# A change to a kernel

A Trainium2 kernel in Tile for eight cores. Each change is traced through the code before it is run; then its result is given, and at the end why.

## The inputs

From the reference program:

~~~python
D_MODEL = 2048
BATCH = 1
SEQ = 512
DEPTH = 1
HEAD_DIM = 64
A_Q_HEADS = 16
A_KV_HEADS = 4
A_GROUP = A_Q_HEADS // A_KV_HEADS
WINDOW = 128
B_HEADS = 16
BLOCK = 128
D_FF = ((8 * D_MODEL // 3 + 255) // 256) * 256
EPS = 1e-6
A_Q_W = A_Q_HEADS * HEAD_DIM
A_KV_W = A_KV_HEADS * HEAD_DIM
B_W = B_HEADS * HEAD_DIM
IN_SPLITS = (A_Q_W, A_KV_W, A_KV_W, B_W, B_W, B_W, D_MODEL, D_MODEL)
IN_WIDTH = sum(IN_SPLITS)
IN_OFFSETS = tuple(int(o) for o in np.cumsum(IN_SPLITS)[:-1])
kernel_name = "hybrid_swa_sink_stickbreaking_gated"
_drawn_inputs = setup_float32
def setup_float32(seed: int = 0) -> dict:
    key = jax.random.key(0)
    ks = jax.random.split(key, 12)
    f32 = jnp.float32
    def w(k, shape, fan_in):
        return jax.random.normal(k, shape, f32) * (fan_in ** -0.5)
    def gain(k, shape):
        return 1.0 + 0.02 * jax.random.normal(k, shape, f32)
    return {
        "x": jax.random.normal(ks[0], (BATCH, SEQ, D_MODEL), f32),
        "norm_mix_g": gain(ks[1], (DEPTH, D_MODEL)),
        "w_in": w(ks[2], (DEPTH, D_MODEL, IN_WIDTH), D_MODEL),
        "sink_logits": 0.5 * jax.random.normal(ks[3], (DEPTH, A_Q_HEADS), f32),
        "w_branch_a": w(ks[4], (DEPTH, A_Q_W, D_MODEL), A_Q_W),
        "w_branch_b": w(ks[5], (DEPTH, B_W, D_MODEL), B_W),
        "w_out": w(ks[6], (DEPTH, D_MODEL, D_MODEL), D_MODEL),
        "norm_ffn_g": gain(ks[7], (DEPTH, D_MODEL)),
        "w_ffn_in": w(ks[8], (DEPTH, D_MODEL, 2 * D_FF), D_MODEL),
        "w_ffn_down": w(ks[9], (DEPTH, D_FF, D_MODEL), D_FF),
        "norm_final_g": gain(ks[10], (D_MODEL,)),
    }
def setup_float32(seed=0):
    import zlib
    import numpy as np
    out = dict(_drawn_inputs(seed))
    spreads = {}
    factors = {'norm_mix_g': 5.139, 'sink_logits': 16.011, 'norm_ffn_g': 4.046, 'norm_final_g': 8.205}
    for name, (base, spread) in spreads.items():
        noise = np.random.default_rng([zlib.crc32(name.encode()), seed]).standard_normal(out[name].shape)
        drawn = base * np.exp(spread * noise) if base else spread * noise
        out[name] = __import__('jax').numpy.asarray(drawn.astype(out[name].dtype))
    for name, factor in factors.items():
        out[name] = (out[name] * factor).astype(out[name].dtype)
    return out
def setup_inputs():
    return {k: jnp.asarray(v).astype(jnp.bfloat16) for k, v in setup_float32(0).items()}
~~~

## The kernel

This version passes the check below.

~~~python
import numpy as np
from concourse import bass, mybir
BF = mybir.dt.bfloat16
F16 = mybir.dt.float16
F32 = mybir.dt.float32
F32R = mybir.dt.float32r
ACTF = mybir.ActivationFunctionType
ALU = mybir.AluOpType
AX = mybir.AxisListType
PSUM = bass.MemoryType.PSUM
EIGHT = ("core_a", "core_b", "hbm")
D = 2048
KT = 16
S = 512
CH = 256
NEG = -1.0e30
EPS = 1e-6
def input_shard_spec():
    return {
        "x": (None, None, EIGHT),
        "norm_mix_g": (None, EIGHT),
        "sink_logits": (None, EIGHT),
        "w_branch_a": (None, None, EIGHT),
        "w_branch_b": (None, None, EIGHT),
        "w_out": (None, None, EIGHT),
        "norm_ffn_g": (None, EIGHT),
        "w_ffn_down": (None, None, EIGHT),
        "norm_final_g": (EIGHT,),
    }
def _bias_table():
    q = np.arange(128)[:, None]
    k = np.arange(256)[None, :]
    dist = 128 + q - k
    valid = (dist >= 0) & (dist < 128)
    tab = np.empty((8, 128, 2, 256), np.float32)
    for c in range(8):
        for h in range(2):
            slope = 2.0 ** (-8.0 * (2 * c + h + 1) / 16)
            tab[c, :, h, :] = np.where(valid, -slope * dist, NEG)
    return tab.reshape(8 * 128, 512)
def kernel(tc, ins, outs):
    nc = tc.nc
    out = outs[0]
    G = [list(range(8))]
    import contextlib
    es = contextlib.ExitStack()
    with es:
        P = lambda name, **kw: es.enter_context(tc.tile_pool(name=name, **kw))
        cst = P("cst", bufs=1)
        wts = P("wts", bufs=1)
        big = P("big", bufs=1)
        reg = P("reg", bufs=1)
        mgp = P("mgp", bufs=1)
        wk = P("wk", bufs=2)
        ps_mm = P("ps_mm", bufs=2, space=PSUM)
        ps_z = P("ps_z", bufs=4, space=PSUM)
        ps_pt = P("ps_pt", bufs=1, space=PSUM)
        ps_o = P("ps_o", bufs=1, space=PSUM)
        es.enter_context(tc.manual_schedule())
        def ld(dst, src):
            nc.sync.dma_start(out=dst, in_=src)
        xown = cst.tile([128, 4, 256], BF, name="xown")
        xr = ins["x"][0].rearrange("(t p) c -> p t c", p=128)
        apid = nc.scalar.partition_id()
        ld(xown[:, 0:2, :], xr[:, 0:2, :])
        gmb = cst.tile([128, 2], BF, name="gmb")
        ld(gmb[:], ins["norm_mix_g"][0].rearrange("(t p) -> p t", p=128))
        ld(xown[:, 2:4, :], xr[:, 2:4, :])
        ahalf = apid // 2
        pid = nc.sync.partition_id()
        half_pid = pid // 2
        identb = cst.tile([128, 128], BF, name="identb")
        nc.gpsimd.memset(identb[:], 0.0)
        nc.gpsimd.affine_select(
            out=identb[:], in_=identb[:], compare_op=ALU.not_equal, fill=1.0, base=0,
            pattern=[[-1, 128]], channel_multiplier=1,
        )
        ones = cst.tile([128, 128], BF, name="ones")
        nc.vector.memset(ones[:], 1.0)
        nones = cst.tile([128, 128], F16, name="nones")
        nc.vector.memset(nones[:], -1.0)
        mhalf = cst.tile([128, 4], F32, name="mhalf")
        nc.vector.memset(mhalf[:], -0.5)
        qp = {b: cst.tile([128, S], F16, name=f"qp{b}") for b in "AB"}
        vA = cst.tile([128, 4, 64], BF, name="vA")
        vB = cst.tile([128, 4, 128], BF, name="vB")
        w_in = ins["w_in"][0]
        def wcols(c0, n):
            return w_in[:, bass.ds(c0, n)].rearrange("(k p) c -> p k c", p=128)
        wq = {}
        for nm, o, n in (("qB", 0, 128), ("kB", 4096, 128), ("v", 8192, 192), ("qA", 14336, 128)):
            wq[nm] = reg.tile([128, KT, n], BF, name="w" + nm, offset=o)
        wg = [reg.tile([128, KT, 256], BF, name=f"wg{b}", offset=22528 + 8192 * b) for b in range(2)]
        def ghalf(pid_, t):
            return w_in[:, bass.ds(pid_ * 256 + 4608, 256)].rearrange("(r t p) c -> t p r c", t=2, p=128)[t]
        nc.scalar.dma_start(out=wg[0][:, 0:KT:2, :], in_=ghalf(apid, 0))
        nc.scalar.preload_act_table_set("natural_log_exp_and_others")
        def warm(n):
            wm = ps_o.tile([128, 512], F32, name="o")
            for _ in range(n):
                nc.tensor.matmul(
                    wm[:], lhsT=ones[:], rhs=ones[:].unsqueeze(1).broadcast_to([128, 4, 128]), start=True, stop=True
                )
        XS = 2.0 ** -6
        gms = cst.tile([128, 2], F32, name="gms")
        nc.vector.tensor_scalar_mul(gms[:], gmb[:], XS)
        hm = {(t, c): cst.tile([128, CH], F16, name=f"hm{t}{c}") for t, c in ((0, 0), (0, 1), (1, 1))}
        hms = cst.tile([128, CH // 2 + 4], F32, name="hm10")
        hm[1, 0] = hms[:, 0:CH // 2].bitcast(F16)
        ssx = hms[:, CH // 2:CH // 2 + 4]
        hT = {
            (t, c): reg.tile([128, 8, CH], F16, name=f"hT{t}{c}", offset=38912 + 8192 * t + 4096 * c)
            for t, c in ((0, 0), (0, 1), (1, 1))
        }
        hTs = cst.tile([128, 8, CH // 2 + 4], F32, name="hT10")
        hT[1, 0] = hTs[:, :, 0:CH // 2].bitcast(F16)
        ssxa = hTs[:, :, CH // 2:CH // 2 + 4]
        warm(4)
        xps = {}
        for c in range(2):
            for t in range(2):
                tp = ps_z.tile([128, CH], BF, name="z")
                for o in range(2):
                    nc.tensor.transpose(
                        tp[:, o * 128:(o + 1) * 128], xown[:, 2 * c + o, t * 128:(t + 1) * 128], identb[:]
                    )
                xps[t, c] = tp
                if t == 0:
                    nc.vector.tensor_scalar_mul(hm[0, c][:], tp[:], gms[:, 0:1])
                    if c == 1:
                        nc.vector.memset(wg[0][:, 1, 0:2], 0.0)
                elif c == 0:
                    nc.scalar.activation(hm[1, 0], tp[:], ACTF.Copy, scale=gms[:, 1:2])
        warm(6)
        xT = cst.tile([128, 2, S], BF, name="xT")
        junk = wts.tile([128, 4, 256], BF, name="jx", offset=16384)
        for i in range(4):
            if i < 2:
                nc.scalar.activation(junk[:, i, :], xown[:, i, :], ACTF.Square, accum_out=ssx[:, i:i + 1])
            else:
                nc.vector.scalar_tensor_tensor(
                    out=junk[:, i, :], in0=xown[:, i, :], scalar=1.0, in1=xown[:, i, :],
                    op0=ALU.mult, op1=ALU.mult, accum_out=ssx[:, i:i + 1],
                )
        for t, c in xps:
            nc.scalar.copy(xT[:, t, c * CH:(c + 1) * CH], xps[t, c][:])
        nc.scalar.activation(hm[1, 1][:], xps[1, 1][:], ACTF.Copy, scale=gms[:, 1:2])
        def bcast(dst, src, pat):
            sm = sems.pop(0)
            inc = cc.remote_dma_broadcast_einops(dst, src, remote_sem=sm, repeat=pat)
            cc.wait_inc(sm, inc, acquire=[dst])
        def hold(tile_):
            nc.gpsimd.memset(tile_, 0.0)
        shared = [hT[0, 0][:], hT[0, 1][:], hTs[:], hT[1, 1][:]]
        with tc.collective(replica_groups=G, shared_outs=shared, sems=4) as cc:
            sems = list(cc.sems)
            bcast(hT[0, 0][:], hm[0, 0][:], "R p f -> S p R f")
            bcast(hT[0, 1][:], hm[0, 1][:], "R p f -> S p R f")
            bcast(hTs[:], hms[:], "R p f -> S p R f")
            hold(wg[0][:, 11, 0:2])
            ntri = cst.tile([128, 128], F16, name="ntri")
            nc.gpsimd.affine_select(
                out=ntri[:], in_=nones[:], compare_op=ALU.is_ge, fill=0.0, base=0,
                pattern=[[-1, 128]], channel_multiplier=1,
            )
            maskB = cst.tile([128, 128], BF, name="maskB")
            nc.gpsimd.memset(maskB[:], 0.0)
            nc.gpsimd.affine_select(
                out=maskB[:], in_=maskB[:], compare_op=ALU.is_gt, fill=NEG, base=0,
                pattern=[[1, 128]], channel_multiplier=-1,
            )
            bcast(hT[1, 1][:], hm[1, 1][:], "R p f -> S p R f")
            hold(wq["qA"][:, 0, 0:2])
        ident16 = cst.tile([128, 128], F16, name="ident16")
        nc.vector.tensor_copy(ident16[:], identb[:])
        def wcols_t(c0, n, t):
            return w_in[:, bass.ds(c0, n)].rearrange("(r t p) c -> t p r c", t=2, p=128)[t]
        for a, b in ((0, 5), (5, 8)):
            ld(wg[0][:, 2 * a + 1:2 * b:2, :], ghalf(pid, 1)[:, a:b])
        for t in range(2):
            ld(wq["qA"][:, t::2, :], wcols_t(pid * 128, 128, t))
        ld(wq["v"][:, :, 0:64], wcols((pid % 2) * 256 + half_pid * 64 + 1024, 64))
        for t in range(2):
            ld(wq["v"][:, t::2, 64:192], wcols_t(pid * 128 + 3584, 128, t))
        ld(wq["qB"][:], wcols(pid * 128 + 1536, 128))
        ld(wq["kB"][:], wcols(pid * 128 + 2560, 128))
        bias = cst.tile([128, 2, 256], F32, name="bias")
        btab = nc.inline_tensor(_bias_table(), name="btab")
        ld(bias[:], btab[bass.ds(pid * 128, 128), :].rearrange("p (h k) -> p h k", h=2))
        sink = cst.tile([128, 2], BF, name="sink")
        ld(sink[:], ins["sink_logits"][0].partition_broadcast(128))
        gff = cst.tile([128, 2], BF, name="gff")
        ld(gff[:], ins["norm_ffn_g"][0].rearrange("(t p) -> p t", p=128))
        gfin = cst.tile([128, 256], BF, name="gfin")
        ld(gfin[:], ins["norm_final_g"][:].partition_broadcast(128))
        negsink = cst.tile([128, 2, 2], F32, name="negsink")
        sinkf = cst.tile([128, 2, 2], F32, name="sinkf")
        gfff = cst.tile([128, 2], F32, name="gfff")
        xTg = reg.tile([128, 2, S], F32, name="xTg", offset=47104)
        inv4 = cst.tile([128, 4], F32, name="inv4")
        epsx = cst.tile([128, 1], F32, name="epsx")
        nc.vector.memset(epsx[:], EPS * XS * XS)
        invx = cst.tile([128, S], F32, name="invx")
        def rms_x():
            ms = wk.tile([128, 4], F32, name="ms")
            nc.vector.tensor_reduce(out=ms[:], in_=ssxa.rearrange("p r o -> p o r"), axis=AX.X, op=ALU.add)
            nc.scalar.activation(inv4[:], ms[:], ACTF.Ln, scale=XS * XS / D, bias=epsx[:])
            nc.scalar.activation(inv4[:], inv4[:], ACTF.Exp, scale=-0.5)
            inv_diag(inv4, inv4d)
        inv4d = reg.tile([128, 4, 128], F32R, name="inv4d", offset=47104)
        onesr = cst.tile([128, 128], F32R, name="onesr")
        nc.vector.tensor_copy(onesr[:], ones[:])
        def inv_diag(inv, dg):
            for o in range(inv.shape[1]):
                nc.vector.tensor_scalar_mul(dg[:, o, :], identb[:], inv[:, o:o + 1])
        def inv_spread(dg, ib):
            nc.tensor.matmul(ib[:], lhsT=onesr[:], rhs=dg[:].rearrange("p o q -> p (o q)"), start=True, stop=True)
        def rms_spread():
            ib = ps_z.tile([128, S], F32, name="z")
            inv_spread(inv4d, ib)
            nc.scalar.copy(invx[:], ib[:])
        kT = {b: cst.tile([128, S], F16, name=f"kT{b}") for b in "AB"}
        KS = [(t, r) for t in range(2) for r in range(8)]
        def mm_kb(acc, w, col, lo, hi):
            for n in range(lo, hi):
                t, r = KS[n]
                for c in range(2):
                    nc.tensor.matmul(
                        acc[:, c * CH:(c + 1) * CH], lhsT=w[:, 2 * r + t, col:col + 128], rhs=hT[t, c][:, r, :],
                        start=n == 0 and c == 0, stop=n == KT - 1 and c == 1,
                    )
                yield 0.262
        def q_evac(b, acc):
            nc.vector.scalar_tensor_tensor(
                out=qp[b][:], in0=acc[:], scalar=0.125, in1=invx[:], op0=ALU.mult, op1=ALU.mult,
            )
        def run(it):
            for _ in it:
                pass
        OTm = {(b, c): cst.tile([128, CH], BF, name=f"OTm{b}{c}") for b in "AB" for c in range(2)}
        OT = {}
        for b, c in OTm:
            OT[b, c] = (big if b == "A" else reg).tile(
                [128, 8, CH], BF, name=f"OT{b}{c}", offset=c * 4096 + (22528 if b == "B" else 0)
            )
        sg = [cst.tile([128, 4, CH], F16, name=f"sg{c}") for c in range(2)]
        def filler():
            for t in range(2):
                acc = ps_mm.tile([128, S], F32, name="mm")
                yield from mm_kb(acc, wg[1], t * 128, 0, 16)
                g_evac(1, t, acc)
        kvm = cst.tile([128, 4, 64], F16, name="kvm")
        kvall = big.tile([128, 8, 4, 64], F16, name="kvall", offset=0)
        kdup = cst.tile([128, 4, 128], F16, name="kdup")
        def project_v():
            for i0 in range(2):
                va = ps_mm.tile([128, 2, 192], F32, name="mm")
                for t in range(2):
                    for o in range(2):
                        for r in range(8):
                            nc.tensor.matmul(
                                va[:, o, :], lhsT=hT[t, i0][:, r, o * 128:(o + 1) * 128], rhs=wq["v"][:, 2 * r + t, :],
                                start=t == o == r == 0, stop=t == 1 and o == 1 and r == 7,
                            )
                for o in range(2):
                    i = 2 * i0 + o
                    nc.scalar.activation(kvm[:, i, :], va[:, o, 0:64], ACTF.Copy, scale=inv4[:, i:i + 1])
                for o in range(2):
                    i = 2 * i0 + o
                    nc.vector.tensor_scalar_mul(vB[:, i, :], va[:, o, 64:192], inv4[:, i:i + 1])
        def k_pick():
            for d in range(2):
                nc.scalar.copy(
                    kdup[:, :, 64 * d:64 * d + 64], kvall[:, bass.ds(ahalf * 2, 1), :, :].rearrange("p o i z -> p (o i) z")
                )
        def v_pick():
            nc.scalar.copy(vA[:], kvall[:, bass.ds(ahalf * 2 + 1, 1), :, :].rearrange("p o i z -> p (o i) z"))
        def kA_tr():
            tp = ps_pt.tile([128, 4, 128], F16, name="pt")
            for i in range(4):
                nc.tensor.transpose(tp[:, i, :], kdup[:, i, :], ident16[:])
            nc.scalar.copy(kT["A"][:], tp[:].rearrange("p i t -> p (i t)"))
        def g_evac(b, t, acc):
            for c in range(2):
                nc.vector.tensor_tensor(
                    out=sg[c][:, 2 * b + t, :], in0=acc[:, c * CH:(c + 1) * CH], in1=invx[:, c * CH:(c + 1) * CH],
                    op=ALU.mult,
                )
        FL = filler()
        spent = [0.0]
        def fill(us):
            end = spent[0] + us
            while spent[0] < end:
                v = next(FL, None)
                if v is None:
                    return
                spent[0] += v
        accg = [ps_mm.tile([128, S], F32, name="mm") for _ in range(2)]
        def mm_quarter(m, t, c, rs=range(8)):
            for r in rs:
                nc.tensor.matmul(
                    accg[m][:, c * CH:(c + 1) * CH], lhsT=wg[0][:, 2 * r + t, m * 128:(m + 1) * 128],
                    rhs=hT[t, c][:, r, :], start=t == 0 and c == 0 and r == 0, stop=t == 1 and c == 1 and r == 7,
                )
        for c in range(2):
            for m in range(2):
                mm_quarter(m, 0, c)
        for rs in (range(5), range(5, 8)):
            for m in range(2):
                mm_quarter(m, 1, 0, rs)
        rms_x()
        for m in range(2):
            mm_quarter(m, 1, 1)
        rms_spread()
        for m in range(2):
            g_evac(0, m, accg[m])
        acc = ps_z.tile([128, S], F32, name="z")
        run(mm_kb(acc, wq["qA"], 0, 0, 16))
        q_evac("A", acc)
        project_v()
        with tc.collective(replica_groups=G, shared_outs=[kvall[:]], sems=1, stream="kv") as cc:
            sems = list(cc.sems)
            bcast(kvall[:], kvm[:], "R p i z -> S p R i z")
            hold(wg[1][:, 0, 0:2])
        ld(wg[1][:], wcols(pid * 256 + 6656, 256))
        wbr = [reg.tile([128, 8, 256], BF, name=f"wbr{b}", offset=55296 + 4096 * b) for b in range(2)]
        ld(wbr[0][:], ins["w_branch_a"][0].rearrange("(k p) c -> p k c", p=128))
        ld(wbr[1][:], ins["w_branch_b"][0].rearrange("(k p) c -> p k c", p=128))
        wo = reg.tile([128, KT, 256], BF, name="wo", offset=63488)
        ld(wo[:], ins["w_out"][0].rearrange("(k p) c -> p k c", p=128))
        wfa = wts.tile([128, KT, 2, 256], BF, name="wfa", offset=0)
        wfb = wts.tile([128, KT, 896], BF, name="wfb", offset=16384)
        w_ff = ins["w_ffn_in"][0]
        def fcols(c0, n):
            return w_ff[:, bass.ds(c0, n)].rearrange("(k p) c -> p k c", p=128)
        for g in range(2):
            ld(wfa[:, :, g, :], fcols(pid * 704 + 5632 * g, 256))
        nc.vector.tensor_scalar_mul(negsink[:], sink[:].unsqueeze(1).broadcast_to([128, 2, 2]), -1.0)
        nc.vector.tensor_copy(sinkf[:], sink[:].unsqueeze(1).broadcast_to([128, 2, 2]))
        nc.vector.tensor_copy(gfff[:], gff[:])
        for t in range(2):
            nc.vector.tensor_scalar_mul(xTg[:, t, :], xT[:, t, :], gfff[:, t:t + 1])
        GR = [[3, 2], [1], [0]]
        units = [(h, g) for g in range(3) for h in range(2)]
        zt, segs_of, sp_of, a_of = {}, {}, {}, {}
        for u in units:
            segs, w = [], 0
            for kb in GR[u[1]]:
                segs.append((kb, w))
                w += S - 128 * kb
            segs_of[u] = (segs, w)
        Lt = {}
        def b_mask(*gs):
            for g in gs:
                for h in range(2):
                    zt[h, g] = ps_z.tile([128, S], F32, name="z")
                    for kb, o in segs_of[h, g][0]:
                        nc.tensor.matmul(
                            zt[h, g][:, o:o + 128], lhsT=identb[:], rhs=maskB[:], start=o == 0, stop=kb == GR[g][-1]
                        )
        def b_z(*gs):
            for g in gs:
                for kb, o in segs_of[0, g][0]:
                    for h in range(2):
                        hr = slice(64 * h, 64 * h + 64)
                        nc.tensor.matmul(
                            zt[h, g][:, o:o + S - 128 * kb], lhsT=kT["B"][hr, kb * 128:(kb + 1) * 128],
                            rhs=qp["B"][hr, kb * 128:S], start=False, stop=True, skip_group_check=True,
                        )
                for h in range(2):
                    u = h, g
                    n, w = units.index(u) % 4, segs_of[u][1]
                    Lt[u] = big.tile([128, S], F32, name=f"L{n}", offset=8192 + 2048 * n)
                    nc.vector.tensor_scalar_min(Lt[u][:, 0:w], zt[u][:, 0:w], 30.0)
        def b_log(*us):
            for u in us:
                L, w = Lt[u], segs_of[u][1]
                nc.scalar.activation(L[:, 0:w], L[:, 0:w], ACTF.Exp)
            for u in us:
                L, w = Lt[u], segs_of[u][1]
                nc.scalar.activation(L[:, 0:w], L[:, 0:w], ACTF.Ln, bias=1.0)
        def b_sp(u):
            h, g = u
            segs, w = segs_of[u]
            sp = mgp.tile([128, S], F16, name=f"sp{h}{g}", offset=1024 * (3 * h + g))
            nc.vector.tensor_tensor(out=sp[:, 0:w], in0=zt[u][:, 0:w], in1=Lt[u][:, 0:w], op=ALU.max)
            for kb, o in segs:
                sp_of[h, kb] = (sp, o)
                if kb == 3:
                    suf[h, 3] = [(sp, o, 128)]
        suf = {}
        def b_suffix(h, kb):
            e = nc.gpsimd if kb == 2 else nc.vector
            sp, o = sp_of[h, kb]
            sf = mgp.tile([128, 256], F16, name=f"sf{h}{kb}", offset=12288 + 512 * (2 * h + kb - 1))
            for n, (s2, o2, w) in enumerate(suf[h, kb + 1]):
                e.tensor_tensor(
                    out=sf[:, 128 * n:128 * n + w], in0=sp[:, o + 128 * n + 128:o + 128 * n + 128 + w],
                    in1=s2[:, o2:o2 + w], op=ALU.add,
                )
            suf[h, kb] = [(sp, o, 128), (sf, 0, S - 128 * kb - 128)]
        def b_back(u):
            h, g = u
            segs, w = segs_of[u]
            z = zt[u]
            for kb, o in segs:
                sp, so = sp_of[h, kb]
                n = S - 128 * kb
                end = kb == segs[-1][0]
                nc.tensor.matmul(
                    z[:, o:o + n], lhsT=ntri[:], rhs=sp[:, so:so + n], start=False, stop=end and kb == 3,
                    skip_group_check=True,
                )
                off = o + 128
                for s2, o2, n2 in suf[h, kb + 1] if kb < 3 else ():
                    nc.tensor.matmul(
                        z[:, off:off + n2], lhsT=nones[:], rhs=s2[:, o2:o2 + n2], start=False,
                        stop=end and off + n2 == o + n, skip_group_check=True,
                    )
                    off += n2
            a = mgp.tile([128, S], BF, name=f"a{h}{g}", offset=1024 * (6 + 3 * h + g))
            nc.scalar.activation(a[:, 0:w], z[:, 0:w], ACTF.Exp)
            for kb, o in segs:
                a_of[h, kb] = (a, o)
        def b_out():
            ob = ps_o.tile([128, S], F32, name="o")
            seq = sorted(a_of, key=lambda t: (t[1], t[0]))
            for n, (h, kb) in enumerate(seq):
                a, o = a_of[h, kb]
                nc.tensor.matmul(
                    ob[64 * h:64 * h + 64, kb * 128:S], lhsT=vB[:, kb, h * 64:h * 64 + 64], rhs=a[:, o:o + S - 128 * kb],
                    start=n < 2, stop=n >= len(seq) - 2,
                )
            return ob
        ast = {}
        def a_score(pr):
            scs = [ps_z.tile([128, 2, 256], F32, name="z") for _ in range(2)]
            for o in range(2):
                i = 2 * pr + o
                ks = 128 if i == 0 else 0
                for h in range(2):
                    hr = slice(64 * h, 64 * h + 64)
                    nc.tensor.matmul(
                        scs[h][:, o, ks:256], lhsT=qp["A"][hr, i * 128:i * 128 + 128],
                        rhs=kT["A"][hr, 128 * (i - 1) + ks:128 * (i + 1)], start=True, stop=True,
                    )
            for o in range(2):
                i = 2 * pr + o
                ks = 128 if i == 0 else 0
                sb = reg.tile([128, 2, 256], F32, name=f"sb{i}", offset=22528 + 2048 * i)
                for h in range(2):
                    nc.vector.tensor_tensor_reduce(
                        sb[:, h, ks:256], scs[h][:, o, ks:256], bias[:, h, ks:256], scale=-1.0,
                        scalar=negsink[:, 0, h:h + 1], op0=ALU.add, op1=ALU.min, accum_out=nm4[pr][:, o, h:h + 1],
                    )
                ast[i] = [ks, sb]
        nm4 = [cst.tile([128, 2, 2], F32, name=f"nm4{pr}") for pr in range(2)]
        es4 = [cst.tile([128, 2, 2], F32, name=f"es4{pr}") for pr in range(2)]
        l4 = [cst.tile([128, 2, 2], F32, name=f"l4{pr}") for pr in range(2)]
        def a_exp(pr):
            nm, es_, l = nm4[pr], es4[pr], l4[pr]
            nc.vector.tensor_tensor(out=es_[:], in0=sinkf[:], in1=nm[:], op=ALU.add)
            for o in range(2):
                i = 2 * pr + o
                ks, sb = ast[i]
                p = reg.tile([128, 2, 256], F16, name=f"p{i}", offset=14336 + 1024 * i)
                for h in range(2):
                    nc.scalar.activation(
                        p[:, h, ks:256], sb[:, h, ks:256], ACTF.Exp, scale=-1.0, bias=nm[:, o, h:h + 1],
                        accum_out=l[:, o, h:h + 1]
                    )
                ast[i] = [ks, p]
            nc.scalar.activation(es_[:], es_[:], ACTF.Exp)
        def a_norm(pr):
            es_, l = es4[pr], l4[pr]
            nc.vector.tensor_tensor(out=l[:], in0=l[:], in1=es_[:], op=ALU.add)
            nc.vector.reciprocal(l[:], l[:])
            for o in range(2):
                i = 2 * pr + o
                dg = reg.tile([128, 2, 128], F16, name=f"dg{i}", offset=20480 + 512 * i)
                for h in range(2):
                    (nc.gpsimd if o else nc.vector).tensor_scalar_mul(dg[:, h, :], ident16[:], l[:, o, h:h + 1])
                ast[i].append(dg)
        def a_tr(i):
            ks, p, dg = ast[i]
            pt_ps = ps_pt.tile([128, 2, 2, 128], F32, name="pt")
            b0 = ks // 128
            for h in range(2):
                for kb in range(b0, 2):
                    nc.tensor.matmul(
                        pt_ps[:, h, kb, :], lhsT=p[:, h, kb * 128:(kb + 1) * 128], rhs=dg[:, h, :], start=True, stop=True
                    )
            pt = wk.tile([128, 2, 2, 128], BF, name="ptsb")
            nc.scalar.copy(pt[:, :, b0:2, :], pt_ps[:, :, b0:2, :])
            ast[i] = pt
        def a_out(c):
            oa = ps_o.tile([128, 2, 128], F32, name="o")
            seq = [(o, h, kb) for o in range(2) for kb in range(2) for h in range(2) if c or o or kb]
            for n, (o, h, kb) in enumerate(seq):
                i = 2 * c + o
                first = kb == 0 or i == 0
                nc.tensor.matmul(
                    oa[64 * h:64 * h + 64, o, :], lhsT=vA[:, i - 1 + kb, :], rhs=ast[i][:, h, kb, :],
                    start=first, stop=kb == 1,
                )
            nc.vector.tensor_copy(OTm["A", c][:], oa[:].rearrange("p o q -> p (o q)"))
        u = units
        MGm = [[cst.tile([128, CH], BF, name=f"MGm{c}{t}") for t in range(2)] for c in range(2)]
        MG = [[mgp.tile([128, 8, CH], BF, name=f"MG{c}{t}", offset=8192 * c + 4096 * t) for t in range(2)] for c in range(2)]
        accq = ps_o.tile([128, S], F32, name="o")
        run(mm_kb(accq, wq["qB"], 0, 0, 14))
        k_pick()
        kA_tr()
        v_pick()
        run(mm_kb(accq, wq["qB"], 0, 14, 16))
        acck = ps_mm.tile([128, S], F32, name="mm")
        run(mm_kb(acck, wq["kB"], 0, 0, 1))
        a_score(0)
        a_exp(0)
        a_score(1)
        a_exp(1)
        a_norm(0)
        q_evac("B", accq)
        run(mm_kb(acck, wq["kB"], 0, 1, 14))
        b_mask(0, 1)
        run(mm_kb(acck, wq["kB"], 0, 14, 16))
        a_tr(0)
        nc.vector.tensor_tensor(out=kT["B"][:], in0=acck[:], in1=invx[:], op=ALU.mult)
        a_norm(1)
        fill(1.0)
        a_tr(1)
        b_z(0, 1)
        b_log((0, 0), (1, 0))
        a_out(0)
        with tc.collective(replica_groups=G, shared_outs=[OT["A", c][:] for c in range(2)], sems=2, stream="otA") as cc:
            sems = list(cc.sems)
            bcast(OT["A", 0][:], OTm["A", 0][:], "R p f -> S p R f")
            fill(0.6)
            a_tr(2)
            b_sp(u[0])
            b_sp(u[1])
            for h in range(2):
                b_suffix(h, 2)
            fill(1.2)
            a_tr(3)
            b_log(u[2])
            fill(0.3)
            b_back(u[0])
            b_back(u[1])
            a_out(1)
            bcast(OT["A", 1][:], OTm["A", 1][:], "R p f -> S p R f")
            hold(wfb[:, 0, 0:2])
            ld(wfb[:, 0:8, 0:448], fcols(pid * 704 + 256, 448)[:, 0:8])
        b_log(u[3])
        b_sp(u[2])
        fill(0.8)
        b_mask(2)
        b_z(2)
        b_sp(u[3])
        b_log(u[4], u[5])
        fill(0.8)
        b_back(u[2])
        fill(0.3)
        b_back(u[3])
        for h in range(2):
            b_suffix(h, 1)
        b_sp(u[4])
        b_sp(u[5])
        fill(0.8)
        b_back(u[4])
        b_back(u[5])
        fill(0.5)
        ob = b_out()
        with tc.collective(replica_groups=G, shared_outs=[OT["B", c][:] for c in range(2)], sems=2, stream="otB") as cc:
            sems = list(cc.sems)
            for c in range(2):
                nc.vector.tensor_copy(OTm["B", c][:], ob[:, c * CH:(c + 1) * CH])
                bcast(OT["B", c][:], OTm["B", c][:], "R p f -> S p R f")
            fill(1000)
            for c in range(2):
                for t in range(2):
                    nc.scalar.activation(sg[c][:, t::2, :], sg[c][:, t::2, :], ACTF.Sigmoid)
        shared = [m[:] for mm in MG for m in mm]
        with tc.collective(replica_groups=G, shared_outs=shared, sems=4, stream="mg") as cc:
            sems = list(cc.sems)
            def br_mm(acc, c, t, bi):
                for r in range(8):
                    nc.tensor.matmul(
                        acc[:, bi, :], lhsT=wbr[bi][:, r, t * 128:(t + 1) * 128], rhs=OT["AB"[bi], c][:, r, :],
                        start=r == 0, stop=r == 7,
                    )
            def br_merge(acc, c, t):
                m1 = wk.tile([128, 2, CH], F32, name="m1")
                nc.vector.tensor_tensor(out=m1[:], in0=acc[:], in1=sg[c][:, t::2, :], op=ALU.mult)
                nc.vector.tensor_tensor(out=MGm[c][t][:], in0=m1[:, 0, :], in1=m1[:, 1, :], op=ALU.add)
                bcast(MG[c][t][:], MGm[c][t][:], "R p f -> S p R f")
            for c in range(2):
                accs = [ps_mm.tile([128, 2, CH], F32, name="mm") for _ in range(2)]
                if c == 0:
                    br_mm(accs[0], c, 0, 0)
                    br_mm(accs[1], c, 1, 0)
                for t in range(2):
                    if c:
                        br_mm(accs[t], c, t, 0)
                    br_mm(accs[t], c, t, 1)
                    br_merge(accs[t], c, t)
        H2m = [[cst.tile([128, CH], BF, name=f"H2m{c}{t}") for t in range(2)] for c in range(2)]
        H2 = [[big.tile([128, 8, CH], BF, name=f"H2{c}{t}", offset=c * 8192 + t * 4096) for t in range(2)] for c in range(2)]
        x2b = [cst.tile([128, 2, CH], BF, name=f"x2b{c}") for c in range(2)]
        x2t = [cst.tile([128, 2 - c, 256], BF, name=f"x2t{c}") for c in range(2)]
        ssm = [cst.tile([128, 2], F32, name=f"ssm{c}") for c in range(2)]
        ssa = [cst.tile([128, 8, 2], F32, name=f"ssa{c}") for c in range(2)]
        act = {
            (c, j): reg.tile([128, 8, CH], BF, name=f"act{c}{j}", offset=22528 + (6 * c + j) * 4096)
            for c in range(2) for j in range(6)
        }
        ym = [cst.tile([128, 256], BF, name=f"ym{t}") for t in range(4)]
        ssy = [cst.tile([128, 2], F32, name=f"ssy{t}") for t in range(4)]
        ssya = [cst.tile([128, 8, 2], F32, name=f"ssya{t}") for t in range(4)]
        HALVES = [[(0, 256)]] * 3 + [[(0, 192), (192, 256)]]
        epst = cst.tile([128, 1], F32, name="epst")
        nc.vector.memset(epst[:], EPS)
        ya = [mgp.tile([128, 8, 256], BF, name=f"ya{t}", offset=4096 * t) for t in range(4)]
        wd = reg.tile([128, 8, 5, 256], BF, name="wd", offset=0)
        wdh = reg.tile([128, 4, 256], BF, name="wdh", offset=20480)
        wdn = ins["w_ffn_down"][0]
        wdr = wdn.rearrange("(r f) c -> r f c", r=8)
        wdp = wdn.rearrange("(i o f) c -> o f i c", i=4, o=2)
        shared = [*(h[:] for hh in H2 for h in hh), ssa[0][:]]
        with tc.collective(replica_groups=G, shared_outs=shared, sems=5, stream="late") as cc:
            sems = list(cc.sems)
            sqs = {}
            def out_tile(c, t):
                acc = ps_mm.tile([128, CH], F32, name="mm")
                for n, (tk, r) in enumerate(KS):
                    nc.tensor.matmul(
                        acc[:], lhsT=wo[:, 2 * r + tk, t * 128:(t + 1) * 128], rhs=MG[c][tk][:, r, :],
                        start=n == 0, stop=n == KT - 1,
                    )
                xc = xT[:, t, c * CH:(c + 1) * CH]
                nc.vector.scalar_tensor_tensor(
                    out=H2m[c][t][:], in0=acc[:], scalar=gfff[:, t:t + 1], in1=xTg[:, t, c * CH:(c + 1) * CH],
                    op0=ALU.mult, op1=ALU.add,
                )
                x2 = wk.tile([128, CH], F32, name="gt")
                nc.vector.tensor_tensor(out=x2[:], in0=acc[:], in1=xc, op=ALU.add)
                if t == 0:
                    sqs[c] = wk.tile([128, 2, CH], BF, name="pb")
                nc.scalar.activation(sqs[c][:, t, :], x2[:], ACTF.Square)
                nc.scalar.copy(x2b[c][:, t, :], x2[:])
                bcast(H2[c][t][:], H2m[c][t][:], "R p f -> S p R f")
            def ss_part(c):
                sp_ = ps_pt.tile([128, 2], F32, name="pt")
                for o in range(2):
                    for t in range(2):
                        nc.tensor.matmul(
                            sp_[:, o:o + 1], lhsT=sqs[c][:, t, o * 128:(o + 1) * 128], rhs=ones[:, 0:1],
                            start=t == 0, stop=t == 1,
                        )
                nc.vector.tensor_copy(ssm[c][:], sp_[:])
                bcast(ssa[c][:], ssm[c][:], "R p o -> S p R o")
            out_tile(0, 0)
            out_tile(0, 1)
            out_tile(1, 0)
            ss_part(0)
            hold(wfb[:, 8, 0:896])
            ld(wfb[:, 8:16, 0:448], fcols(pid * 704 + 256, 448)[:, 8:16])
            ld(wfb[:, :, 512:896], fcols(pid * 704 + 5632 + 256, 384))
            ld(wfb[:, :, 448:512], fcols(pid * 704 + 5632 + 640, 64))
            out_tile(1, 1)
            nc.scalar.preload_act_table_set("silu_and_others")
        def ffw(j, g, k):
            if j < 2:
                return wfa[:, k, g, j * 128:(j + 1) * 128]
            c0 = 512 * g + (j - 2) * 128
            return wfb[:, k, c0:c0 + 128]
        hls = {}
        def inv_pre(c):
            ms = wk.tile([128, 2], F32, name="ms2")
            nc.vector.tensor_reduce(out=ms[:], in_=ssa[c][:].rearrange("p r o -> p o r"), axis=AX.X, op=ALU.add)
            nc.vector.tensor_scalar(out=ms[:], in0=ms[:], scalar1=1.0 / D, scalar2=EPS, op0=ALU.mult, op1=ALU.add)
            inv2 = wk.tile([128, 2], F32, name="inv2")
            nc.gpsimd.tensor_tensor(out=inv2[:], in0=ms[:], in1=mhalf[:, 0:2], op=ALU.pow)
            hls[c] = wk.tile([128, 2, 128], F32R, name="hl")
            inv_diag(inv2, hls[c])
        inv_pre(0)
        invb = {}
        def inv_bc(c):
            ib_ps = ps_z.tile([128, CH], F32, name="z")
            inv_spread(hls[c], ib_ps)
            invb[c] = wk.tile([128, CH], F32, name="invb")
            nc.scalar.copy(invb[c][:], ib_ps[:])
        def ffn_mm(c, j):
            if j == 5:
                acc = ps_z.tile([128, CH], F32, name="z")
                for n, (t, r) in enumerate(KS):
                    nc.tensor.matmul(
                        acc[:], lhsT=wfb[:, 2 * r + t, 384:512], rhs=H2[c][t][:, r, :],
                        start=n == 0, stop=n == KT - 1,
                    )
                return 64, acc[0:64], acc[64:128]
            acc = ps_z.tile([128, 2, CH], F32, name="z")
            for g in range(2):
                if g == 1 and c == j == 0:
                    ss_part(1)
                for n, (t, r) in enumerate(KS):
                    if g == 1 and c == j == 0 and n == 8:
                        inv_bc(0)
                    nc.tensor.matmul(
                        acc[:, g, :], lhsT=ffw(j, g, 2 * r + t), rhs=H2[c][t][:, r, :],
                        start=n == 0, stop=n == KT - 1,
                    )
            return 128, acc[:, 0, :], acc[:, 1, :]
        def ffn_act(c, j, n, ga, ua):
            ia, iu = (invb[c][0:64], invb[c][64:128]) if j == 5 else (invb[c][:], invb[c][:])
            am = wk.tile([128, CH], BF, name=("am0", "am1", "ptsb")[j % 3])
            gt = wk.tile([128, CH], F32, name="gt")
            nc.vector.tensor_tensor(out=gt[0:n], in0=ga, in1=ia, op=ALU.mult)
            sl = wk.tile([128, CH], F32, name="sl")
            nc.scalar.activation(sl[0:n], gt[0:n], ACTF.Silu)
            ut = wk.tile([128, CH], F32, name="lb")
            nc.vector.tensor_tensor(out=ut[0:n], in0=ua, in1=iu, op=ALU.mult)
            nc.vector.tensor_tensor(out=am[0:n], in0=sl[0:n], in1=ut[0:n], op=ALU.mult)
            bcast(act[c, j][0:n], am[0:n], "R p f -> S p R f")
        def x2_tr(c, a):
            src = x2b[c][32 * a:32 * a + 32].rearrange("p t (o q) -> p o t q", o=2)
            for b in range(4):
                dst = x2t[c][32 * b:32 * b + 32].rearrange("p o (t f) -> p o t f", t=2)
                nc.vector.transpose(
                    dst[:, :, :, 32 * a:32 * a + 32], src[:, 0:2 - c, :, 32 * b:32 * b + 32]
                )
        for c in range(2):
            shared = [act[c, j][:] for j in range(6)] + ([ssa[1][:]] if c == 0 else [])
            with tc.collective(replica_groups=G, shared_outs=shared, sems=len(shared), stream=f"ff{c}") as cc:
                sems = list(cc.sems)
                for j in ((0, 1, 2, 3, 4, 5), (0, 1, 5, 2, 3, 4))[c]:
                    got = ffn_mm(c, j)
                    if c == 0 and j == 3:
                        inv_pre(1)
                    if c == 0 and j == 4:
                        inv_bc(1)
                    ffn_act(c, j, *got)
                    for a in (([0], [1], [2], [3], [], []), ([0, 1], [2, 3], [], [], [], []))[c][j]:
                        x2_tr(c, a)
                    if c == 0 and j == 1:
                        hold(wd[:, 0, 0, 0:2])
                        for r in range(8):
                            ld(wd[:, r], wdr[r, 0:640, :].rearrange("(j p) c -> p j c", p=128))
                        ld(wdh[0:64], wdp[0, 640:704])
                        ld(wdh[64:128], wdp[1, 640:704])
                    if (c, j) == (0, 5) or (c, j) == (1, 2):
                        nc.vector.tensor_copy(act[c, 5][64:128, 0:8:2, :], act[c, 5][0:64, 1:8:2, :])
        inv3s, obs = {}, {}
        def down(tt):
            c, o = divmod(tt, 2)
            tok = slice(o * 128, (o + 1) * 128)
            hv = HALVES[tt]
            for n, (a, b) in enumerate(hv):
                y = ps_mm.tile([128, b - a], F32, name="mm")
                for t in range(2):
                    lo, hi = max(a, 128 * t), min(b, 128 * t + 128)
                    if tt == 3 and lo < hi:
                        nc.tensor.matmul(
                            y[:, lo - a:hi - a], lhsT=x2b[c][:, t, tok], rhs=identb[:, lo - 128 * t:hi - 128 * t],
                            start=lo == a, stop=False,
                        )
                for i in range(4):
                    nc.tensor.matmul(
                        y[:], lhsT=act[c, 5][:, 2 * i, tok], rhs=wdh[:, i, a:b], start=tt < 3 and i == 0, stop=False
                    )
                for j in range(5):
                    for r in range(8):
                        nc.tensor.matmul(
                            y[:], lhsT=act[c, j][:, r, tok], rhs=wd[:, r, j, a:b], start=False,
                            stop=j == 4 and r == 7,
                        )
                if tt < 3:
                    yx = wk.tile([128, 256], F32, name="gt")
                    nc.vector.tensor_tensor(out=yx[:], in0=y[:], in1=x2t[c][:, o, :], op=ALU.add)
                    y = yx
                jk = wk.tile([128, 256], BF, name="jk")
                nc.scalar.activation(jk[:, 0:b - a], y[:], ACTF.Square, accum_out=ssy[tt][:, n:n + 1])
                nc.vector.tensor_tensor(out=ym[tt][:, a:b], in0=y[:], in1=gfin[:, a:b], op=ALU.mult)
                if n == len(hv) - 1:
                    bcast(ssya[tt][:, :, 0:n + 1], ssy[tt][:, 0:n + 1], "R p f -> S p R f")
                bcast(ya[tt][:, :, a:b], ym[tt][:, a:b], "R p f -> S p R f")
        def norm(tt):
            n = len(HALVES[tt])
            ms = wk.tile([128, 1], F32, name="ms3")
            nc.vector.tensor_reduce(out=ms[:], in_=ssya[tt][:, :, 0:n], axis=AX.XY, op=ALU.add)
            inv3 = inv3s[tt] = wk.tile([128, 1], F32, name="inv3")
            nc.scalar.activation(inv3[:], ms[:], ACTF.Sqrt, scale=1.0 / D, bias=epst[:])
            nc.vector.reciprocal(inv3[:], inv3[:])
        def store(tt):
            inv3 = inv3s[tt]
            ob = big.tile([128, D], BF, name=f"ob{tt}", offset=4096 * tt)
            src = ya[tt][:].rearrange("p r f -> p (r f)")
            dst = out[0, tt * 128:(tt + 1) * 128, :]
            for a, b in ((0, 640), (640, 1664)):
                nc.vector.tensor_scalar_mul(ob[:, a:b], src[:, a:b], inv3[:])
                if a == 0:
                    nc.scalar.activation(ob[:, 1664:D], src[:, 1664:D], ACTF.Copy, scale=inv3[:])
                    if tt != 2:
                        nc.scalar.dma_start(out=dst[:, 1664:D], in_=ob[:, 1664:D])
                if tt == 2 and a:
                    b = D
                nc.sync.dma_start(out=dst[:, a:b], in_=ob[:, a:b])
        shared = [*(y[:] for y in ya), *(s_[:] for s_ in ssya)]
        with tc.collective(replica_groups=G, shared_outs=shared, sems=9, stream="down") as cc:
            sems = list(cc.sems)
            nc.scalar.preload_act_table_set("sqrt_and_others")
            for tt in range(4):
                down(tt)
                if tt:
                    store(tt - 1)
                norm(tt)
            store(3)
~~~

## The check

Each version is built for the chip and then run in the instruction-level simulator with its race detector on. The run must end, and the outputs must be finite and agree with the reference within bounds. A version can fail by a data race, a semaphore race, a deadlock, NaN or inf, wrong values, a read of memory that it has not written, or a refusal by the build. The simulator fills memory that was never written with NaN and refuses most reads of bytes that still belong to an earlier tile. Tile gives a tile its slot at its first write; tiles of one tag take their slots in the order in which the code first writes them, while other ready work may be reordered; a deadlock over slots is found when the kernel is built.

## Change 1, to the kernel above

~~~diff
--- before.py
+++ after.py
@@ -607,7 +607,10 @@
         H2m = [[cst.tile([128, CH], BF, name=f"H2m{c}{t}") for t in range(2)] for c in range(2)]
         H2 = [[big.tile([128, 8, CH], BF, name=f"H2{c}{t}", offset=c * 8192 + t * 4096) for t in range(2)] for c in range(2)]
         x2b = [cst.tile([128, 2, CH], BF, name=f"x2b{c}") for c in range(2)]
-        x2t = [cst.tile([128, 2 - c, 256], BF, name=f"x2t{c}") for c in range(2)]
+        x2t = [
+            hTs[:].rearrange("p r f -> p (r f)")[:, 256 * c:256 * c + 256].bitcast(BF).rearrange("p (o f) -> p o f", o=2)
+            for c in range(2)
+        ]
         ssm = [cst.tile([128, 2], F32, name=f"ssm{c}") for c in range(2)]
         ssa = [cst.tile([128, 8, 2], F32, name=f"ssa{c}") for c in range(2)]
         act = {
@@ -618,8 +621,6 @@
         ssy = [cst.tile([128, 2], F32, name=f"ssy{t}") for t in range(4)]
         ssya = [cst.tile([128, 8, 2], F32, name=f"ssya{t}") for t in range(4)]
         HALVES = [[(0, 256)]] * 3 + [[(0, 192), (192, 256)]]
-        epst = cst.tile([128, 1], F32, name="epst")
-        nc.vector.memset(epst[:], EPS)
         ya = [mgp.tile([128, 8, 256], BF, name=f"ya{t}", offset=4096 * t) for t in range(4)]
         wd = reg.tile([128, 8, 5, 256], BF, name="wd", offset=0)
         wdh = reg.tile([128, 4, 256], BF, name="wdh", offset=20480)
@@ -727,7 +728,7 @@
             for b in range(4):
                 dst = x2t[c][32 * b:32 * b + 32].rearrange("p o (t f) -> p o t f", t=2)
                 nc.vector.transpose(
-                    dst[:, :, :, 32 * a:32 * a + 32], src[:, 0:2 - c, :, 32 * b:32 * b + 32]
+                    dst[:, :, :, 32 * a:32 * a + 32], src[:, :, :, 32 * b:32 * b + 32]
                 )
         for c in range(2):
             shared = [act[c, j][:] for j in range(6)] + ([ssa[1][:]] if c == 0 else [])
@@ -757,16 +758,17 @@
             hv = HALVES[tt]
             for n, (a, b) in enumerate(hv):
                 y = ps_mm.tile([128, b - a], F32, name="mm")
+                resid = tt < 3 or n == 0
                 for t in range(2):
                     lo, hi = max(a, 128 * t), min(b, 128 * t + 128)
-                    if tt == 3 and lo < hi:
+                    if lo < hi and not resid:
                         nc.tensor.matmul(
                             y[:, lo - a:hi - a], lhsT=x2b[c][:, t, tok], rhs=identb[:, lo - 128 * t:hi - 128 * t],
                             start=lo == a, stop=False,
                         )
                 for i in range(4):
                     nc.tensor.matmul(
-                        y[:], lhsT=act[c, 5][:, 2 * i, tok], rhs=wdh[:, i, a:b], start=tt < 3 and i == 0, stop=False
+                        y[:], lhsT=act[c, 5][:, 2 * i, tok], rhs=wdh[:, i, a:b], start=resid and i == 0, stop=False
                     )
                 for j in range(5):
                     for r in range(8):
@@ -774,13 +776,17 @@
                             y[:], lhsT=act[c, j][:, r, tok], rhs=wd[:, r, j, a:b], start=False,
                             stop=j == 4 and r == 7,
                         )
-                if tt < 3:
+                if tt and n == 0:
+                    store(tt - 1)
+                if resid:
                     yx = wk.tile([128, 256], F32, name="gt")
-                    nc.vector.tensor_tensor(out=yx[:], in0=y[:], in1=x2t[c][:, o, :], op=ALU.add)
-                    y = yx
+                    nc.vector.tensor_tensor(out=yx[:, 0:b - a], in0=y[:], in1=x2t[c][:, o, a:b], op=ALU.add)
+                    y = yx[:, 0:b - a]
+                else:
+                    y = y[:]
                 jk = wk.tile([128, 256], BF, name="jk")
-                nc.scalar.activation(jk[:, 0:b - a], y[:], ACTF.Square, accum_out=ssy[tt][:, n:n + 1])
-                nc.vector.tensor_tensor(out=ym[tt][:, a:b], in0=y[:], in1=gfin[:, a:b], op=ALU.mult)
+                nc.scalar.activation(jk[:, 0:b - a], y, ACTF.Square, scale=D ** -0.5, accum_out=ssy[tt][:, n:n + 1])
+                nc.vector.tensor_tensor(out=ym[tt][:, a:b], in0=y, in1=gfin[:, a:b], op=ALU.mult)
                 if n == len(hv) - 1:
                     bcast(ssya[tt][:, :, 0:n + 1], ssy[tt][:, 0:n + 1], "R p f -> S p R f")
                 bcast(ya[tt][:, :, a:b], ym[tt][:, a:b], "R p f -> S p R f")
@@ -789,8 +795,7 @@
             ms = wk.tile([128, 1], F32, name="ms3")
             nc.vector.tensor_reduce(out=ms[:], in_=ssya[tt][:, :, 0:n], axis=AX.XY, op=ALU.add)
             inv3 = inv3s[tt] = wk.tile([128, 1], F32, name="inv3")
-            nc.scalar.activation(inv3[:], ms[:], ACTF.Sqrt, scale=1.0 / D, bias=epst[:])
-            nc.vector.reciprocal(inv3[:], inv3[:])
+            nc.gpsimd.tensor_scalar(out=inv3[:], in0=ms[:], scalar1=EPS, scalar2=-0.5, op0=ALU.add, op1=ALU.pow)
         def store(tt):
             inv3 = inv3s[tt]
             ob = big.tile([128, D], BF, name=f"ob{tt}", offset=4096 * tt)
@@ -808,10 +813,7 @@
         shared = [*(y[:] for y in ya), *(s_[:] for s_ in ssya)]
         with tc.collective(replica_groups=G, shared_outs=shared, sems=9, stream="down") as cc:
             sems = list(cc.sems)
-            nc.scalar.preload_act_table_set("sqrt_and_others")
             for tt in range(4):
                 down(tt)
-                if tt:
-                    store(tt - 1)
                 norm(tt)
             store(3)
~~~

### Trace

1. The diff, hunk by hunk.
 - `x2t` changes from two `cst` tiles to views of `hTs` (flattened, floats `256*c` to `256*c+256`, bitcast to bf16, shape [128,2,256] for both c).
 - The `epst` tile and its memset go.
 - `x2_tr` reads the full `src[:, :, :, ...]` instead of `0:2 - c`.
 - In `down`, `resid` is true for tt<3 and for tt=3, n=0. It gates the identity matmuls and the first `start`.
 - `store(tt - 1)` moves into `down(tt)`, after the n=0 matmuls.
 - The evacuation is sliced to `a:b`, and Square gains `scale=D ** -0.5`.
 - `norm` replaces Sqrt and reciprocal by one Pool `tensor_scalar` with add and pow.
 - The sqrt table preload and the old `store` call go.

2. Shape of the view. `hTs` is [128, 8, 132] F32, so a row holds 8*132 = 1056 floats, contiguous after `"p r f -> p (r f)"`. View 0 covers floats 0 to 255 (bytes 0 to 1023) and view 1 covers 256 to 511 (bytes 1024 to 2047). Each bitcasts to 512 bf16 and splits into o=2, f=256. They are disjoint, within 4224 bytes, and 4-byte aligned.

3. Does anyone still need `hTs` when `x2_tr` writes it? Its readers are `hT[1, 0]` (in `mm_quarter`, `mm_kb` and `project_v`) and `ssxa` (in `rms_x`). The last are the `filler()` matmuls over `wg[1]`, which `fill(1000)` exhausts inside the `otB` collective. `x2_tr(0, 0)` first runs in `ff0`, three collectives later. The write is a WAR on the same tile, so the tracked TensorE reads order it.

4. Could a peer's broadcast still land there? `bcast(hTs[:], hms[:], ...)` runs once, and `cc.wait_inc(sm, inc, acquire=[dst])` covers the whole `hTs`. VectorE's own read `ssxa.rearrange(...)` in `rms_x` follows that acquire, and VectorE writes the views much later. No later collective lists `hTs` in `shared_outs`. The remote writes are therefore complete before the overwrite.

5. Is every byte of the views written before its read? For c=0, j=0,1,2,3 give a=0,1,2,3. For c=1, j=0 gives a=0,1 and j=1 gives a=2,3. Each a loops b=0..3 and writes partitions `32b:32b+32`, columns `32a:32a+32` of both t, for both o. After four a values each partition row has o=2 times t=2 times 128 columns, all 512. For c=1 the change makes o=1 valid; the old tile held only o=0. `x2b[1]` is filled by `out_tile(1, 0)` and `out_tile(1, 1)`. The transpose takes the same [32,2,2,32] operands that c=0 already has: one SBUF input, 2-byte in and out, in 32 by 32 blocks.

6. Is the orientation right? `x2b[c]` is [channel p, t, token]. The source is viewed as [p, o, t, q], and block (a, b) goes to partition 32b+q, column t*128+32a+p. So `x2t[c][token, o, t*128+channel]` matches `y`, whose rows are tokens and whose columns are channels a:b.

7. Accumulation flags. For tt=0, n=0, no identity matmul runs, and `start=resid and i==0` is True on i=0, covering all 256 columns. For tt=3, n=0 (0 to 192), the identity is skipped, the i=0 matmul starts over 192 columns, and the residual comes from `x2t[1][:, 1, 0:192]`. For n=1 (192 to 256), t=0 gives lo=192, hi=128 and is skipped; t=1 gives lo=192, hi=256 with `start=lo == a` True over all 64 columns. Then `resid` is False, so the `wdh` matmuls do not restart. The residual is added exactly once in each case. The Trainium skill's PSUM page states that the group's first matmul clears the bits and later ones add, and each bank here holds one group.

8. Evacuation operands. The `tensor_tensor` has one PSUM input, `y`, and one SBUF input. `yx` is [128,256] F32 under tag "gt", the size that tag already holds. For tt=3, n=0 only columns 0 to 192 are written, and `yx[:, 0:b - a]` reads just those. In the other arm `y[:]` is 64 wide. No unwritten column is read.

9. Does `store(tt - 1)` inside `down(tt)` find its names and data? `store` is defined before the loop calls `down`. `inv3s[0]` is set by `norm(0)` before `down(1)`; likewise `inv3s[2]` before `down(3)`. For tt=3, the n=1 pass does not repeat the store, and `store(3)` closes the loop. Four stores cover 512 tokens.

10. Could the move deadlock? VectorE and ScalarE in `store(tt - 1)` wait for peers' `ya[tt-1]`, which each peer sends in `down(tt-1)`, ahead of its own `store(tt-1)`. Dependencies go only backwards in tt. The PSUM slots (`ps_mm`, bufs=2) need evacuations from two tiles earlier: for tt=3, n=1 that is the evacuation of `down(2)`, placed earlier. `inv3` has two slots: `norm(2)` reuses the slot of `inv3s[0]`, whose readers are in `down(1)`. No cycle forms.

11. Does the Pool instruction close a cycle with the broadcasts? `norm(tt-1)` puts a Pool op behind the sum over `ssya[tt-1]`. Even if Pool issues the broadcasts, every peer sends `ssya[tt-1]` before reaching that op, so all cores advance by tt. Semaphores: tt=0..2 pop two each and tt=3 pops three (`ya`, `ssya`, `ya`), which makes nine, matching `sems=9`. The pop order is unchanged.

12. Is the norm arithmetic equal? Square with scale 2048^-0.5 sums y²/2048 per core. `tensor_reduce` over eight cores gives the mean square; adding 1e-6 and raising to -0.5 gives the same reciprocal root, with a positive base. The operands are SBUF [128,1] F32, so Pool's ban on PSUM is respected. `pow` already runs on Pool in `inv_pre`, through `tensor_tensor`. `inv3` goes to VectorE and ScalarE as a tracked cross-engine dependency.

13. Removed table load. Sqrt is the only function that needed that set, and it is gone. Square and Copy remain; the Trainium skill's ScalarE page names copy among the cheap functions in every set and says that the back end inserts a load where one is needed. `epst` had one reader, the removed activation.

14. Output buffers. `ob{tt}` sits at 4096*tt in `big`, over H2, whose last reads are the FFN matmuls ahead of `down`. Moving `store` a few instructions earlier keeps that order.

15. Weighing. Every suspicion has a closing line. The riskiest new access is the transpose into `hTs`, closed by `fill(1000)` for the readers and by `acquire=[dst]` for the remote writes. A residual doubt is whether the builder takes pow in Pool's two-scalar form. A pass is forecast.

Verdict before the run: it passes the check (chance of passing: 87 in 100).

### Result

The version was refused by the build.

~~~text
AssertionError: tensor_scalar on nc.gpsimd: op0=add and op1=pow must each be one of bypass, add, subtract, mult, max, min, is_equal, is_gt, is_ge, is_le, is_lt, the Pool engine's TENSOR_SCALAR op set (neuron-cc: NCC_IXCG966 "Instruction engine check failed (Pool)"; a bit-vector op pair is a Vector-engine-only form there, NCC_IBIR766). not_equal and the bit-vector ops run on nc.vector.tensor_scalar; divide, pow, mod and abs_max on neither engine's tensor_scalar
~~~

## Trying a fix

The message refuses `tensor_scalar` on `nc.gpsimd` with `op0=add` and `op1=pow`. The only such call is the one the change put into `norm`, with `scalar1=EPS, scalar2=-0.5`. Add is in Pool's printed set; pow is not, and the message says that neither engine's `tensor_scalar` takes it, so moving the whole call to `nc.vector` would not help. Step 12 rested on the `tensor_tensor` pow of `inv_pre`, a different instruction; step 15 only left the two-scalar form as a doubt. A repair has to add EPS to the mean square and raise it to -0.5 through an accepted form. `inv_pre` already has both halves: a Vector mult and add, then a Pool `tensor_tensor` pow against `mhalf`. The other printed Pool scalar call, in `a_norm`, only multiplies.

~~~diff
--- before.py
+++ after.py
@@ -796,5 +796,6 @@
             nc.vector.tensor_reduce(out=ms[:], in_=ssya[tt][:, :, 0:n], axis=AX.XY, op=ALU.add)
             inv3 = inv3s[tt] = wk.tile([128, 1], F32, name="inv3")
-            nc.gpsimd.tensor_scalar(out=inv3[:], in0=ms[:], scalar1=EPS, scalar2=-0.5, op0=ALU.add, op1=ALU.pow)
+            nc.vector.tensor_scalar(out=ms[:], in0=ms[:], scalar1=1.0, scalar2=EPS, op0=ALU.mult, op1=ALU.add)
+            nc.gpsimd.tensor_tensor(out=inv3[:], in0=ms[:], in1=mhalf[:, 0:1], op=ALU.pow)
         def store(tt):
             inv3 = inv3s[tt]
~~~

Both new instructions have the forms that `inv_pre` already builds, on [128,1] F32 operands in SBUF. `mhalf` holds -0.5 in a `cst` tile that nothing reuses. Multiplying by 1.0 leaves the mean square unchanged, since `Square` already carries `D ** -0.5`. No tile, semaphore or slot is added, and the order over `tt` stays. What remains is a fault hidden behind the refusal, most plausibly in the `hTs` views or the moved `store`; the trace's checks of both hold. Chance of passing: 88 in 100.

The patched version passed the check.

The run confirms that the build accepts the add on `nc.vector` and the pow as a Pool `tensor_tensor`, and that the outputs agree with the reference; the patched version was not run on a chip. The patch cures the fault for the check. It gives up only the single-instruction form of the norm, adding one Vector instruction per `norm`. The `hTs` views and the moved `store` passed with it, though no run tested either alone.

## Why change 1 failed

Each op of a Pool `tensor_scalar` has to belong to the op set of that instruction; the rule comes from the build's message. Before the change no `tensor_scalar` held a pow: `norm` took its root with `ACTF.Sqrt` and `nc.vector.reciprocal`. The message faults only the ops; it names no dtype, shape or memory space.

On a chip. The build refuses this version, so no program exists and nothing reaches a chip.

The trace in hindsight. Step 12 went wrong in what it drew from a true line: "`pow` already runs on Pool in `inv_pre`, through `tensor_tensor`." It tested memory and arithmetic, then let an op legal in one instruction stand for another with a different op set. Step 15 named the doubt, "whether the builder takes pow in Pool's two-scalar form", yet forecast a pass. In the kernel before the change, `inv_pre` leaves `nc.vector.tensor_scalar` after mult and add and takes the pow against a stored `mhalf`, a detour that hinted at the limit. The op set itself stands only in the message.

Step 10 holds: `norm(2)` takes the slot of `inv3s[0]`, whose readers are in `store(0)`, called from `down(1)`. Step 3's "three collectives later" holds too: after `otB` come `mg`, `late`, then `ff0`, where `x2_tr(0, 0)` runs.

To carry over. When a change puts an ALU op into a different instruction on Pool, check the op against that instruction's own op set: pow in a Pool `tensor_tensor` does not make pow legal in a Pool `tensor_scalar`.
